# A change to a kernel

A Trainium2 kernel in Tile. Each change is traced through the code before it is run; then its result is given, and at the end why.

## The inputs

From the reference program:

~~~python
D_MODEL = 1024
BATCH = 1
SEQ = 1024
DEPTH = 1
CHUNK = 64
Q_BLOCK = 128
GMLP_BLOCK = 128
A_GROUPS = 4
A_GDIM = 64
A_WIDTH = A_GROUPS * A_GDIM
B_HEADS = 4
B_QK_DIM = 64
B_V_DIM = 2 * B_QK_DIM
B_WIDTH = B_HEADS * B_V_DIM
C_HEADS = 4
C_HEAD_DIM = 64
C_WIDTH = C_HEADS * C_HEAD_DIM
IDX_HEADS = 8
IDX_DIM = 32
TOPK_MAX = 256
MIX_WIDTH = A_WIDTH + B_WIDTH + C_WIDTH
FFN_HIDDEN = -(-8 * D_MODEL // (3 * 256)) * 256
OFF_A_U = 0
OFF_A_V = OFF_A_U + A_WIDTH
OFF_B_Q = OFF_A_V + A_WIDTH
OFF_B_K = OFF_B_Q + B_HEADS * 2 * B_QK_DIM
OFF_B_V = OFF_B_K + B_HEADS * 2 * B_QK_DIM
OFF_C_Q = OFF_B_V + B_WIDTH
OFF_C_K = OFF_C_Q + C_WIDTH
OFF_C_V = OFF_C_K + C_WIDTH
OFF_I_Q = OFF_C_V + C_WIDTH
OFF_I_K = OFF_I_Q + IDX_HEADS * IDX_DIM
OFF_I_W = OFF_I_K + IDX_DIM
IN_WIDTH = OFF_I_W + IDX_HEADS
DEEPNORM_ALPHA = (2 * DEPTH) ** 0.25
DEEPNORM_BETA = (8 * DEPTH) ** -0.25
LN_EPS = 1e-5
kernel_name = 'hybrid_gmlp_diffattn_dsa_deepnorm'
_drawn_inputs = setup_inputs
def setup_inputs(seed: int = 0) -> dict:
    key = jax.random.key(seed)
    ks = jax.random.split(key, 20)
    f32 = jnp.float32
    nrm = lambda k, shape: jax.random.normal(k, shape, dtype=f32)
    return {
        'x': nrm(ks[0], (BATCH, SEQ, D_MODEL)),
        'w_in': nrm(ks[1], (DEPTH, D_MODEL, IN_WIDTH)) * D_MODEL ** -0.5,
        'gmlp_w_s': nrm(ks[2], (DEPTH, A_GROUPS, GMLP_BLOCK, GMLP_BLOCK)) * GMLP_BLOCK ** -0.5,
        'gmlp_b_s': 1.0 + 0.1 * nrm(ks[3], (DEPTH, A_GROUPS, GMLP_BLOCK)),
        'gmlp_ln_g': 1.0 + 0.05 * nrm(ks[4], (DEPTH, A_GROUPS, A_GDIM)),
        'gmlp_ln_b': 0.02 * nrm(ks[5], (DEPTH, A_GROUPS, A_GDIM)),
        'lam_q1': 0.1 * nrm(ks[6], (DEPTH, B_QK_DIM)),
        'lam_k1': 0.1 * nrm(ks[7], (DEPTH, B_QK_DIM)),
        'lam_q2': 0.1 * nrm(ks[8], (DEPTH, B_QK_DIM)),
        'lam_k2': 0.1 * nrm(ks[9], (DEPTH, B_QK_DIM)),
        'diff_subln_g': 1.0 + 0.05 * nrm(ks[10], (DEPTH, B_V_DIM)),
        'w_out': nrm(ks[11], (DEPTH, MIX_WIDTH, D_MODEL)) * MIX_WIDTH ** -0.5 * DEEPNORM_BETA,
        'ln1_g': 1.0 + 0.05 * nrm(ks[12], (DEPTH, D_MODEL)),
        'ln1_b': 0.02 * nrm(ks[13], (DEPTH, D_MODEL)),
        'w_gu': nrm(ks[14], (DEPTH, D_MODEL, 2 * FFN_HIDDEN)) * D_MODEL ** -0.5,
        'w_down': nrm(ks[15], (DEPTH, FFN_HIDDEN, D_MODEL)) * FFN_HIDDEN ** -0.5 * DEEPNORM_BETA,
        'ln2_g': 1.0 + 0.05 * nrm(ks[16], (DEPTH, D_MODEL)),
        'ln2_b': 0.02 * nrm(ks[17], (DEPTH, D_MODEL)),
    }
def setup_inputs(seed=0):
    import zlib
    import numpy as np
    out = dict(_drawn_inputs(seed))
    spreads = {}
    factors = {'gmlp_b_s': 3.781,
     'gmlp_ln_g': 8.0,
     'gmlp_ln_b': 37.243,
     'lam_q1': 200.0,
     'lam_k1': 2.678,
     'lam_k2': 200.0,
     'diff_subln_g': 3.55,
     'ln2_b': 2.881}
    for name, (base, spread) in spreads.items():
        noise = np.random.default_rng([zlib.crc32(name.encode()), seed]).standard_normal(out[name].shape)
        drawn = base * np.exp(spread * noise) if base else spread * noise
        out[name] = jnp.asarray(drawn.astype(out[name].dtype))
    for name, factor in factors.items():
        out[name] = (out[name] * factor).astype(out[name].dtype)
    return out
~~~

## The kernel

This version passes the check below.

~~~python
import math
from contextlib import ExitStack
import concourse.bass as bass
import concourse.tile as tile
from concourse import mybir
from concourse.masks import make_identity
from concourse._compat import with_exitstack
F32 = mybir.dt.float32
F32R = mybir.dt.float32r
BF16 = mybir.dt.bfloat16
I32 = mybir.dt.int32
AF = mybir.ActivationFunctionType
OP = mybir.AluOpType
AX = mybir.AxisListType
P = 128
S = 1024
DM = 1024
NT = S // P
KC = DM // P
FF = 2816
NF = FF // P
G = 2
B_Q, B_K, B_V = 512, 1024, 1536
C_Q, C_K, C_V = 2048, 2304, 2560
I_Q, I_K, I_W = 2816, 3072, 3104
IN_W = 3112
NH = 4
SLOPES = [2.0 ** (-2.0 * (h + 1)) for h in range(NH)]
TOPK = 256
ALPHA = 2.0 ** 0.25
LAM_INIT = 0.8 - 0.6 * math.exp(0.0)
EPS = 1e-5
BIG = 3.0e38
GC = math.sqrt(2.0 / math.pi)
SEL_BLOCKS = [2, 3, 4, 5, 6, 7]
def pieces(n):
    r = []
    o = 0
    while o < n:
        w = min(512, n - o)
        r.append((o, max(w, 256)))
        o += w
    return r
@with_exitstack
def trunk(
    ctx: ExitStack,
    tc: tile.TileContext,
    x, w_in, w_s, b_s, a_g, a_b, lq1, lk1, lq2, lk2, sub_g,
    w_out, ln1_g, ln1_b, w_gu, w_down, ln2_g, ln2_b, out,
):
    nc = tc.nc
    x2 = x[0]
    win = w_in[0].rearrange("(k p) e -> p k e", p=P)
    wout = w_out[0].rearrange("(k p) d -> p k d", p=P)
    wgu = w_gu[0].rearrange("(k p) f -> p k f", p=P)
    wdn = w_down[0]
    pool = ctx.enter_context(tc.tile_pool(name="pool", bufs=1))
    psum = ctx.enter_context(tc.tile_pool(name="psum", bufs=2, space=bass.MemoryType.PSUM))
    dram = ctx.enter_context(tc.tile_pool(name="dram", bufs=1, space=bass.MemoryType.DRAM))
    def tl(tag, bufs, name, shape=(P, 1024), dt=F32):
        return pool.tile(list(shape), dt, tag=tag, bufs=bufs, name=name)
    def st(name, shape=(P, 1024), dt=F32R):
        return tl("st", 12, name, shape, dt)
    def pp(name, shape=(P, 1024), dt=F32):
        return tl("p", 4, name, shape, dt)
    def vt(name, shape=(P, 4, 256)):
        return tl("v", 3, name, shape)
    def big(name):
        return tl("big", 4, name, (P, KC, 512), F32R)
    def small(name, w=1, dt=F32, bufs=5):
        return pool.tile([P, w], dt, tag=f"s_{name}", bufs=bufs, name=name)
    def ps_mm(name):
        return psum.tile([P, 512], F32, tag="mm", bufs=2, name=name)
    def ps_tr(name):
        return psum.tile([P, 512], F32, tag="tr", bufs=2, name=name)
    def ps_qk(name):
        return psum.tile([P, 512], F32, tag="qk", bufs=3, name=name)
    def ps_av(name):
        return psum.tile([P, 512], F32, tag="av", bufs=1, name=name)
    def f(ap):
        return ap.bitcast(F32)
    V, A, GP = nc.vector, nc.scalar, nc.gpsimd
    def sub(eng, o, a, b):
        eng.tensor_tensor(o, a, b, OP.subtract)
    def rawload(src, name, shape):
        raw = tl("raw", 2, f"raw_{name}", shape)
        nc.sync.dma_start(raw, src)
        return raw
    def wsplit(raw, name, shape, lo_eng, hi=None, lo=None):
        if hi is None:
            hi = tl("hi", 3, f"hi_{name}", shape, F32R)
            lo = tl("lo", 3, f"lo_{name}", shape, F32R)
        if lo_eng is GP:
            GP.tensor_scalar(hi, raw, 1.0, 1.0, op0=OP.mult, op1=OP.mult)
        else:
            A.activation(hi, raw, AF.Copy)
        sub(lo_eng, lo, raw, f(hi))
        return hi, lo
    def wload(src, name, shape, lo_eng, hi=None, lo=None):
        return wsplit(rawload(src, name, shape), name, shape, lo_eng, hi, lo)
    def mm3(ps, lh, ll, rh, rl, first, last):
        nc.tensor.matmul(ps, lh, rh, start=first, stop=False)
        nc.tensor.matmul(ps, lh, rl, start=False, stop=False)
        nc.tensor.matmul(ps, ll, rh, start=False, stop=last)
    def row_bcast(vec, n):
        return bass.AP(tensor=vec.tensor, offset=vec.offset, ap=[[0, P], [1, n]])
    ident = pool.tile([P, P], F32, name="ident")
    make_identity(nc, ident)
    mhalf = pool.tile([P, 8], F32, name="mhalf")
    V.memset(mhalf, -0.5)
    def rsqrt(o, var, eps, w, pre=None):
        t = small(f"rv{w}", w)
        if pre is None:
            V.tensor_scalar(t, var, eps, None, op0=OP.add)
        else:
            V.tensor_scalar(t, var, pre, eps, op0=OP.mult, op1=OP.add)
        GP.tensor_tensor(o, t, mhalf[:, 0:w], OP.pow)
    xTh = [big(f"xTh{i}") for i in range(2)]
    xTl = [big(f"xTl{i}") for i in range(2)]
    def transpose_split(src, th, tl_, col, wide=False):
        for q in range(0, KC, 4):
            ps = (ps_qk if wide else ps_tr)("pst")
            for j in range(4):
                nc.tensor.transpose(ps[:, j * P:(j + 1) * P], src[:, (q + j) * P:(q + j + 1) * P], ident)
            v = ps.rearrange("p (a b) -> p a b", a=4)
            o = th[:, q:q + 4, col:col + P]
            A.activation(o, v, AF.Copy)
            sub(V, tl_[:, q:q + 4, col:col + P], v, f(o))
    MK = 72
    xr = []
    for t in range(NT):
        xr.append(st(f"x_{t}", dt=F32))
        nc.sync.dma_start(xr[t], x2[t * P:(t + 1) * P, :])
        if t == 3:
            riq = [rawload(win[:, :, I_Q:I_Q + P], "iq0", [P, KC, P])]
            rk = tl("raw", 2, "raw_ik", (P, KC, MK))
            nc.sync.dma_start(rk[:, :, 0:32], win[:, :, I_K:I_K + 32])
            nc.sync.dma_start(rk[:, :, 32:72], win[:, :, I_K:I_K + 40])
    for t in range(NT):
        transpose_split(xr[t], xTh[t // 4], xTl[t // 4], (t % 4) * P, t % 2 == 0)
    dist = tl("dist", 1, "dist")
    di = pp("di", dt=I32)
    GP.iota(di, pattern=[[-1, S]], base=896, channel_multiplier=1)
    dn = pp("dn")
    V.tensor_copy(dist, di)
    V.tensor_scalar(dn, dist, -1.0, None, op0=OP.mult)
    V.tensor_tensor(dist, dist, dn, OP.min)
    V.memset(dist[0:64, 960:1024], -BIG)
    def proj_t(wh, wl, m, half, w0=0, w=512):
        ps = ps_mm("psp")
        for k in range(KC):
            mm3(ps[0:m, w0:w0 + w], wh[:, k, 0:m], wl[:, k, 0:m],
                xTh[half][:, k, w0:w0 + w], xTl[half][:, k, w0:w0 + w], k == 0, k == KC - 1)
        return ps
    ikh, ikl = wsplit(rk, "ik", [P, KC, MK], GP)
    kst = st("kst")
    iwT = pp("iwT", (8, S))
    for half in range(2):
        ps = proj_t(ikh, ikl, MK, half)
        sl = slice(half * 512, half * 512 + 512)
        A.activation(kst[0:64, sl], ps[0:64], AF.Copy)
        sub(V, kst[64:128, sl], ps[0:64], f(kst[0:64, sl]))
        V.tensor_scalar(iwT[:, sl], ps[64:72], 0.0625, None, op0=OP.mult)
    iw = pool.tile([P, NT, 8], F32, name="iw")
    pw = ps_tr("psw")
    for t in range(NT):
        nc.tensor.transpose(pw[:, t * 8:(t + 1) * 8], iwT[:, t * P:(t + 1) * P], ident[0:8, 0:8])
    V.tensor_copy(iw, pw[:, 0:64].rearrange("p (a b) -> p a b", a=NT))
    qst = []
    for c in range(2):
        if c == 1:
            riq.append(rawload(win[:, :, I_Q + P:I_Q + 2 * P], "iq1", [P, KC, P]))
        wh, wl = wsplit(riq[c], f"iq{c}", [P, KC, P], GP)
        hq = st(f"hq{c}", (P, 768))
        lq = st(f"lq{c}", (P, 768))
        for half, w0, w in ((0, 256, 256), (1, 0, 512)):
            ps = proj_t(wh, wl, P, half, w0, w)
            o = half * 512 + w0 - 256
            A.activation(hq[:, o:o + w], ps[:, w0:w0 + w], AF.Copy)
            sub(V, lq[:, o:o + w], ps[:, w0:w0 + w], f(hq[:, o:o + w]))
        for j in range(4):
            q = st(f"qst{c}_{j}", (P, 768))
            for r in range(4):
                srct = hq if r % 2 == 0 else lq
                nc.sync.dma_start(f(q[32 * r:32 * r + 32, :]), f(srct[32 * j:32 * j + 32, :]))
            qst.append(q)
    lamv = []
    for nm, (a, b) in enumerate(((lq1, lk1), (lq2, lk2))):
        ta = pp("la", (P, 64))
        tb = pp("lb", (P, 64))
        nc.sync.dma_start(ta, row_bcast(a, 64))
        nc.sync.dma_start(tb, row_bcast(b, 64))
        V.tensor_tensor(ta, ta, tb, OP.mult)
        r = small(f"lr{nm}", 1, bufs=1)
        V.tensor_reduce(out=r, in_=ta, axis=AX.X, op=OP.add)
        A.activation(r, r, AF.Exp)
        lamv.append(r)
    neglam = small("neglam", 1, bufs=1)
    sub(V, neglam, lamv[1], lamv[0])
    V.tensor_scalar(neglam, neglam, LAM_INIT, None, op0=OP.subtract)
    subg = pool.tile([P, P], F32, name="subg")
    nc.sync.dma_start(subg, row_bcast(sub_g, P))
    V.tensor_scalar(subg, subg, 1.0 - LAM_INIT, None, op0=OP.mult)
    def proj_n(col, evac):
        ws = [wload(win[:, g * 4:(g + 1) * 4, col:col + 256], f"n{col}_{g}", [P, 4, 256], GP) for g in range(2)]
        yield
        for t in range(0, NT, 2):
            ps = ps_mm("psn")
            for r in range(2):
                sl = slice((t % 4 + r) * P, (t % 4 + r) * P + P)
                o = ps[:, 256 * r:256 * r + 256]
                for k in range(KC):
                    wh, wl = ws[k // 4]
                    mm3(o, xTh[t // 4][:, k, sl], xTl[t // 4][:, k, sl],
                        wh[:, k % 4], wl[:, k % 4], k == 0, k == KC - 1)
            evac(t, ps)
            yield
    def values(col, name, tiles):
        def ev(t, ps):
            v = ps.rearrange("p (a b) -> p a b", a=2)
            for m in range(2):
                if t == 0:
                    tiles.append(vt(f"{name}{m}", (P, NT, P)))
                A.activation(tiles[m][:, t:t + 2], v[:, :, m * P:m * P + P], AF.Copy)
        return proj_n(col, ev)
    mixd = [dram.tile([P, DM], F32, name=f"mixd{i}") for i in range(NT)]
    x1d = [dram.tile([P, DM], F32, name=f"x1d{i}") for i in range(NT)]
    sc_all = tl("sc", 1, "sc_all", (P, 4224))
    SC = {}
    o = 0
    for i in SEL_BLOCKS:
        SC[i] = sc_all[:, o:o + P * (i + 1)]
        o += P * (i + 1)
    def index():
      for i in SEL_BLOCKS:
        n = P * (i + 1)
        for h in range(8):
            r = pp("rl")
            for o, w in pieces(n):
                ps = ps_qk("psi")
                nc.tensor.matmul(ps[:, 0:w], qst[h][:, (i - 2) * P:(i - 1) * P], kst[:, o:o + w], start=True, stop=True)
                w = min(w, n - o)
                A.activation(r[:, o:o + w], ps[:, 0:w], AF.Relu)
            wcol = iw[:, i, h:h + 1]
            if h == 0:
                GP.tensor_scalar(SC[i], r[:, 0:n], wcol, 1.0, op0=OP.mult, op1=OP.mult)
            elif h == 1:
                GP.tensor_scalar(r[:, 0:n], r[:, 0:n], wcol, 1.0, op0=OP.mult, op1=OP.mult)
                GP.tensor_tensor(SC[i], SC[i], r[:, 0:n], OP.add)
            else:
                V.scalar_tensor_tensor(SC[i], r[:, 0:n], wcol, SC[i], op0=OP.mult, op1=OP.add)
            if h == 7:
                V.memset(SC[i][0:64, n - 64:n], -BIG)
            yield
    def gmlp():
        wsr = pp("wsr", (P, 4, P))
        nc.sync.dma_start(wsr, w_s[0].rearrange("g t s -> t g s"))
        gm = st("gm", dt=F32)
        wst = gm[:, 0:512].rearrange("p (g c) -> p g c", g=4)
        pt = ps_tr("psg")
        for g in range(4):
            nc.tensor.transpose(pt[:, g * P:(g + 1) * P], wsr[:, g], ident)
        V.tensor_copy(wst, pt.rearrange("p (a b) -> p a b", a=4))
        V.memset(wst[64:128, :, 0:64], 0.0)
        ga = gm[:, 512:1024].rearrange("p (g c) -> p g c", g=2)
        nc.sync.dma_start(ga[:, 0], row_bcast(a_g, 256))
        nc.sync.dma_start(ga[:, 1], row_bcast(a_b, 256))
        bs = small("bs", 4, bufs=1)
        with nc.allow_non_contiguous_dma("bias columns"):
            nc.sync.dma_start(bs, b_s[0].rearrange("g t -> t g"))
        def gelu2(ps):
            tt = st("g1", (P, 2, 512), F32)
            t0, t1 = tt[:, 0], tt[:, 1]
            A.activation(t0, ps, AF.Copy)
            A.activation(t1, t0, AF.Square)
            V.tensor_scalar(t1, t1, 0.044715 * GC, GC, op0=OP.mult, op1=OP.add)
            V.tensor_tensor(t1, t1, t0, OP.mult)
            A.activation(t1, t1, AF.Tanh)
            V.scalar_tensor_tensor(t1, t1, 1.0, t0, op0=OP.add, op1=OP.mult)
            return t0, t1
        sgs = [st(f"sg{q}", (P, 2, 512), F32) for q in range(2)]
        def q8(ap):
            return ap.rearrange("p (g c) -> p g c", g=8)
        def ev_v(t, ps):
            t0, t1 = gelu2(ps)
            mu = small("gmu", 8, bufs=2)
            va = small("gva", 8, bufs=2)
            rs = small("grs", 8, bufs=2)
            V.tensor_reduce(out=mu, in_=q8(t1), axis=AX.X, op=OP.add)
            V.tensor_scalar(mu, mu, 1.0 / 64, None, op0=OP.mult)
            V.tensor_tensor(q8(t1), q8(t1), mu[:, :, None].to_broadcast([P, 8, 64]), OP.subtract)
            A.activation(t0, t1, AF.Square)
            V.tensor_reduce(out=va, in_=q8(t0), axis=AX.X, op=OP.add)
            rsqrt(rs, va, 4.0 * EPS, 8, pre=1.0 / 64)
            V.tensor_tensor(q8(t1), q8(t1), rs[:, :, None].to_broadcast([P, 8, 64]), OP.mult)
            t2 = t1.rearrange("p (r c) -> p r c", r=2)
            GP.tensor_tensor(t2, t2, ga[:, 0:1].to_broadcast([P, 2, 256]), OP.mult)
            GP.tensor_tensor(t2, t2, ga[:, 1:2].to_broadcast([P, 2, 256]), OP.add)
            sg = ps_tr("sg")
            for r in range(2):
                for g in range(4):
                    o = 256 * r + 64 * g
                    nc.tensor.matmul(sg[:, o:o + 64], wst[:, g], t1[:, o:o + 64], start=True, stop=True)
            sd = sgs[t // 4][:, (t // 2) % 2]
            b4 = bs[:, None, :, None].to_broadcast([P, 2, 4, 64])
            V.tensor_tensor(sd.rearrange("p (r g c) -> p r g c", r=2, g=4), sg.rearrange("p (r g c) -> p r g c", r=2, g=4), b4, OP.add)
        gv = proj_n(256, ev_v)
        def ev_u(t, ps):
            t0, t1 = gelu2(ps)
            V.scalar_tensor_tensor(t1, t1, 0.5, sgs[t // 4][:, (t // 2) % 2], op0=OP.mult, op1=OP.mult)
            for r in range(2):
                nc.sync.dma_start(mixd[t + r][:, 0:256], t1[:, 256 * r:256 * r + 256])
        return gv, proj_n(0, ev_u)
    ACT_B = [5, 6, 7]
    DVE_B = [2, 3, 4]
    NB = 3
    keys = {}
    for e in "da":
        keys[e] = pool.tile([P, NB], I32, name=f"key_{e}")
        V.memset(keys[e], 0)
    lim = pool.tile([P, NB], F32, name="lim")
    for j, i in enumerate(ACT_B):
        V.memset(lim[:, j:j + 1], 2.0 * (TOPK - 0.25) - P * (i + 1))
    junk_d = pool.tile([P, P * (DVE_B[-1] + 1)], BF16, name="junk_d")
    junk_a = pool.tile([P, S], BF16, name="junk_a")
    def as_float(dst, k):
        t = small("bt", NB, I32, 2)
        V.tensor_scalar(t, k, 31, 0x7FFFFFFF, op0=OP.arith_shift_right, op1=OP.bitwise_and)
        V.scalar_tensor_tensor(dst, k, -1, t, op0=OP.bitwise_xor, op1=OP.bitwise_xor)
    zero = pool.tile([P, NB], I32, name="zero")
    V.memset(zero, 0)
    flips = {}
    def bisect(b, e):
        key = keys[e]
        cnt = small(f"cnt_{e}", NB, F32, 2)
        fl = small(f"fl_{e}", NB, I32, 2)
        if b == 31:
            cf = zero
        else:
            cf = small(f"cf_{e}", NB, I32, 2)
            V.scalar_tensor_tensor(cf, key, 1 << b, flips[e], op0=OP.bitwise_or, op1=OP.bitwise_xor)
        if e == "d":
            for j, i in enumerate(DVE_B):
                V.tensor_scalar(junk_d[:, 0:P * (i + 1)], SC[i], f(cf)[:, j:j + 1], None,
                                op0=OP.is_ge, op1=OP.add, accum_out=cnt[:, j:j + 1])
            V.tensor_scalar(fl, cnt, TOPK - 0.25, None, op0=OP.is_ge)
        else:
            for j, i in enumerate(ACT_B):
                A.activation(junk_a[:, 0:P * (i + 1)], SC[i], AF.Sign, bias=f(cf)[:, j:j + 1], accum_out=cnt[:, j:j + 1])
            V.tensor_tensor(fl, cnt, lim, OP.is_ge)
        V.scalar_tensor_tensor(key, fl, b, key, op0=OP.logical_shift_left, op1=OP.bitwise_or)
        if b == 31:
            m = pool.tile([P, NB], I32, name=f"flip_{e}")
            V.tensor_scalar(m, key, 31, 0x7FFFFFFF, op0=OP.arith_shift_right, op1=OP.bitwise_and)
            V.tensor_scalar(m, m, -1 if e == "d" else 0x7FFFFFFF, None, op0=OP.bitwise_xor)
            flips[e] = m
    def settle():
        key = keys["a"]
        lo = small("nlo", NB, I32, 1)
        hi = small("nhi", NB, I32, 1)
        ca = small("nca", NB, I32, 1)
        V.tensor_scalar(lo, key, 0xFFFF, None, op0=OP.bitwise_and)
        V.tensor_scalar(lo, lo, 1, None, op0=OP.add)
        V.tensor_scalar(hi, key, 16, 0xFFFF, op0=OP.logical_shift_right, op1=OP.bitwise_and)
        V.tensor_scalar(ca, lo, 16, None, op0=OP.logical_shift_right)
        V.tensor_tensor(hi, hi, ca, OP.add)
        V.tensor_scalar(lo, lo, 0xFFFF, None, op0=OP.bitwise_and)
        nxt = small("nxt", NB, I32, 1)
        V.scalar_tensor_tensor(nxt, hi, 16, lo, op0=OP.logical_shift_left, op1=OP.bitwise_or)
        cf = small("ncf", NB, I32, 1)
        as_float(cf, nxt)
        cnt = small("ncnt", NB, F32, 1)
        for j, i in enumerate(ACT_B):
            junk = pp("junk", dt=F32)
            V.tensor_scalar(junk[:, 0:P * (i + 1)], SC[i], f(cf)[:, j:j + 1], None,
                            op0=OP.is_ge, op1=OP.add, accum_out=cnt[:, j:j + 1])
        fl = small("nfl", NB, I32, 1)
        V.tensor_scalar(fl, cnt, TOPK - 0.25, None, op0=OP.is_ge)
        V.copy_predicated(key, fl, nxt)
    thrs = {}
    def select(i):
        e = "d" if i in DVE_B else "a"
        j = (DVE_B if e == "d" else ACT_B).index(i)
        if e not in thrs:
            thrs[e] = pool.tile([P, NB], I32, name=f"thr_{e}")
            as_float(thrs[e], keys[e])
        n = P * (i + 1)
        th = f(thrs[e])[:, j:j + 1]
        eq = pp("eq")[:, 0:n]
        cum = pp("cum")[:, 0:n]
        nj = small("need", bufs=2)
        V.tensor_scalar(eq, SC[i], th, None, op0=OP.is_gt, op1=OP.add, accum_out=nj)
        V.tensor_scalar(nj, nj, -1.0, float(TOPK), op0=OP.mult, op1=OP.add)
        V.tensor_scalar(eq, SC[i], th, None, op0=OP.is_equal)
        V.tensor_tensor_scan(cum, eq, eq, 0.0, OP.add, OP.bypass)
        V.scalar_tensor_tensor(eq, cum, nj, eq, op0=OP.is_gt, op1=OP.mult)
        V.scalar_tensor_tensor(eq, SC[i], th, eq, op0=OP.is_lt, op1=OP.add)
        V.scalar_tensor_tensor(SC[i], eq, -BIG, dist[:, S - n:S], op0=OP.mult, op1=OP.min)
    def q_stacks(col, scales, name, res):
        wh, wl = wload(win[:, :, col:col + P], name, [P, KC, P], GP)
        yield
        q0 = st(f"{name}_0")
        q1 = st(f"{name}_1")
        res += [q0, q1]
        for half in range(2):
            ps = proj_t(wh, wl, P, half)
            sl = slice(half * 512, half * 512 + 512)
            A.activation(q0[0:64, sl], ps[0:64], AF.Copy, scale=scales[0])
            A.activation(q1[64:128, sl], ps[64:128], AF.Copy, scale=scales[1])
            V.scalar_tensor_tensor(q0[64:128, sl], ps[0:64], scales[0], f(q0[0:64, sl]), op0=OP.mult, op1=OP.subtract)
            V.scalar_tensor_tensor(q1[0:64, sl], ps[64:128], scales[1], f(q1[64:128, sl]), op0=OP.mult, op1=OP.subtract)
            yield
    def k_stacks(col, name, rh, rl):
        wh, wl = wload(win[:, :, col:col + P], name, [P, KC, P], GP)
        yield
        kh = [st(f"{name}_h{m}") for m in range(2)]
        kl = [st(f"{name}_l{m}") for m in range(2)]
        rh += kh
        rl += kl
        for half in range(2):
            ps = proj_t(wh, wl, P, half)
            sl = slice(half * 512, half * 512 + 512)
            for m in range(2):
                a = slice(64 * m, 64 * m + 64)
                b = slice(64 - 64 * m, 128 - 64 * m)
                A.activation(kh[m][a, sl], ps[a], AF.Copy)
                sub(V, kl[m][a, sl], ps[a], f(kh[m][a, sl]))
                nc.sync.dma_start(f(kh[m][b, sl]), f(kh[m][a, sl]))
                nc.sync.dma_start(f(kl[m][b, sl]), f(kl[m][a, sl]))
            yield
    def softmax(i, q, kh, kl, bias, slope):
        n = P * (i + 1)
        p = pp("p")
        nm = None
        sm = small("sm")
        for o, w in pieces(n):
            ps = ps_qk("psq")
            nc.tensor.matmul(ps[:, 0:w], q[:, i * P:(i + 1) * P], kh[:, o:o + w], start=True, stop=False)
            nc.tensor.matmul(ps[:, 0:w], q[:, i * P:(i + 1) * P], kl[:, o:o + w], start=False, stop=True)
            w = min(w, n - o)
            prev = BIG if nm is None else nm
            nm = small(f"nm{o}")
            V.tensor_tensor_reduce(out=p[:, o:o + w], in0=ps[:, 0:w], in1=bias[:, o:o + w], scale=-slope, scalar=prev,
                                   op0=OP.add, op1=OP.min, accum_out=nm)
        A.activation(p[:, 0:n], p[:, 0:n], AF.Exp, bias=nm, scale=-1.0, accum_out=sm)
        return p, sm
    def attend(i, a, vsl, ps):
        nk = i + 1
        for j0 in range(0, nk, 4):
            jn = min(4, nk - j0)
            pt = ps_tr("psa")
            for j in range(jn):
                nc.tensor.transpose(pt[:, j * P:(j + 1) * P], a[:, (j0 + j) * P:(j0 + j + 1) * P], ident)
            at = tl("at", 3, "at", (P, 512))
            A.activation(at[:, 0:jn * P], pt[:, 0:jn * P], AF.Copy)
            for j in range(jn):
                nc.tensor.matmul(ps, at[:, j * P:(j + 1) * P], vsl(j0 + j), start=(j0 + j == 0), stop=(j0 + j == nk - 1))
    def diff_unit(h, i, qs, kh, kl, vb):
        n = P * (i + 1)
        bias = dist[:, S - n:S]
        p1, s1 = softmax(i, qs[0], kh[0], kl[0], bias, SLOPES[h])
        p2, s2 = softmax(i, qs[1], kh[1], kl[1], bias, SLOPES[h])
        r1, r2 = small("r1"), small("r2")
        V.reciprocal(r2, s2)
        V.scalar_tensor_tensor(r2, s1, neglam, r2, op0=OP.mult, op1=OP.mult)
        V.scalar_tensor_tensor(p1[:, 0:n], p2[:, 0:n], r2, p1[:, 0:n], op0=OP.mult, op1=OP.add)
        V.reciprocal(r1, s1)
        ps = ps_av("pso")
        attend(i, p1, lambda j: vb[:, j], ps[:, 0:P])
        ss = small("ss")
        A.activation(junk_a[:, 0:P], ps[:, 0:P], AF.Square, scale=r1, accum_out=ss)
        rs = small("rs")
        rsqrt(rs, ss, EPS, 1, pre=1.0 / P)
        V.tensor_tensor(rs, rs, r1, OP.mult)
        ob = tl("o", 2, "ob", (P, P))
        V.scalar_tensor_tensor(ob, ps[:, 0:P], rs, subg, op0=OP.mult, op1=OP.mult)
        nc.sync.dma_start(mixd[i][:, 256 + h * P:256 + (h + 1) * P], ob)
    bits = list(range(31, -1, -1))
    def bisect_steps(n):
        for _ in range(min(n, len(bits))):
            b = bits.pop(0)
            bisect(b, "a")
            bisect(b, "d")
            if not bits:
                settle()
    def run(gen, n=100):
        for _ in range(n):
            if next(gen, 0) == 0:
                break
    def stream(gens):
        gens = list(gens)
        for j, g in enumerate(gens):
            if j == 0:
                run(g, 1)
            k = 0
            for _ in g:
                k += 1
                if k == 1 and j + 1 < len(gens):
                    run(gens[j + 1], 1)
                yield
    def heads(qcol, kcol, scales, name):
        r = ([], [], [])
        return r, [q_stacks(qcol, scales, f"{name}q", r[0]), k_stacks(kcol, f"{name}k", r[1], r[2])]
    vb, vc = [[], []], []
    v01, v23, vcg = values(B_V, "vb0", vb[0]), values(B_V + 256, "vb2", vb[1]), values(C_V, "vc", vc)
    hb, gb = zip(*[heads(B_Q + h * P, B_K + h * P, [0.125 / SLOPES[h]] * 2, f"b{h}") for h in range(NH)])
    hc, gc = zip(*[heads(C_Q + c * P, C_K + c * P, [0.125 / SLOPES[2 * c], 0.125 / SLOPES[2 * c + 1]], f"c{c}")
                   for c in range(2)])
    ix = index()
    fill = stream([v01, *gb[0], *gb[1], *gb[2], v23, *gb[3], vcg, *gc[0]])
    for q in range(6):
        run(ix, 8)
        run(fill, 1)
    nfill = [6, 8, 4, 8]
    nstep = [10, 12, 7, 3]
    for h in range(NH):
        qs, kh, kl = hb[h]
        if h == 0:
            run(fill, 2)
            nfill[0] -= 2
        for i in range(NT):
            diff_unit(h, i, qs, kh, kl, vb[h // 2][h % 2])
            run(fill, nfill[h] * (i + 1) // NT - nfill[h] * i // NT)
            bisect_steps(nstep[h] * (i + 1) // NT - nstep[h] * i // NT)
            if h == 3 and i in (5, 6):
                select(i - 3)
    gv, gu = gmlp()
    fill = stream([gv, gu, *gc[1]])
    def dsa_pair(c, i):
        n = P * (i + 1)
        bias = SC[i] if i in SC else dist[:, S - n:S]
        oc = tl("o", 2, "oc", (P, P))
        q, kh, kl = hc[c]
        ps = ps_av("psc")
        for m in range(2):
            h = 2 * c + m
            p, r = softmax(i, q[m], kh[m], kl[m], bias, SLOPES[h])
            V.reciprocal(r, r)
            hs = slice(64 * m, 64 * m + 64)
            attend(i, p, lambda j: vc[c][:, j, hs], ps[:, hs])
            V.tensor_scalar(oc[:, hs], ps[:, hs], r, None, op0=OP.mult)
        nc.sync.dma_start(mixd[i][:, 768 + c * P:768 + (c + 1) * P], oc)
    def layer_norm(z, gt, bt, eps, add_eng, parts=1):
        stt = small("lst", 12, bufs=2)
        mv = small("lmv", 2, bufs=2)
        for q in range(2):
            V.bn_stats(stt[:, 6 * q:6 * q + 6], z[:, 512 * q:512 * q + 512])
        V.bn_aggr(mv, stt)
        rs = small("lrs", 1, bufs=2)
        rsqrt(rs, mv[:, 1:2], eps, 1)
        nb = small("lnb", 1, bufs=2)
        V.scalar_tensor_tensor(nb, mv[:, 0:1], -1.0, rs, op0=OP.mult, op1=OP.mult)
        w = DM // parts
        for q in range(parts):
            sl = slice(q * w, q * w + w)
            A.activation(z[:, sl], z[:, sl], AF.Identity, bias=nb, scale=rs)
            V.tensor_tensor(z[:, sl], z[:, sl], gt[:, sl], OP.mult)
            add_eng.tensor_tensor(z[:, sl], z[:, sl], bt[:, sl], OP.add)
            yield sl
    def load_gb(g, b, name, alloc):
        gt = alloc(f"{name}g")
        bt = alloc(f"{name}b")
        nc.sync.dma_start(gt, row_bcast(g, DM))
        nc.sync.dma_start(bt, row_bcast(b, DM))
        return gt, bt
    zs, ms = [None] * NT, [None] * NT
    wo = [[], []]
    x1Th, x1Tl = [None] * 2, [None] * 2
    def mix_in(t):
        mx = tl("raw", 2, "mx")
        nc.sync.dma_start(mx, mixd[t])
        nh, nl, shp = f"mTh{t}", f"mTl{t}", (P, KC, P)
        if t == 4:
            ms[t] = st(nh, shp), st(nl, shp)
        elif t == 3:
            ms[t] = pp(nh, shp, F32R), pp(nl, shp, F32R)
        else:
            ms[t] = tl("hi", 3, nh, shp, F32R), tl("lo", 3, nl, shp, F32R)
        transpose_split(mx, *ms[t], 0)
    def z_in(t):
        zs[t] = vt("z0", (P, DM)) if t == 0 else st(f"z{t}", dt=F32) if t < 3 else pp("z3") if t == 3 else zb[:, t - 4]
        A.dma_start(zs[t], x2[t * P:(t + 1) * P, :])
    def out_half(t, d):
        mh, ml = ms[t]
        ps = ps_mm("psz")
        for k in range(KC):
            wh, wl = wo[d][k // 2]
            mm3(ps, mh[:, k], ml[:, k], wh[:, k % 2], wl[:, k % 2], k == 0, k == KC - 1)
        zz = zs[t][:, d * 512:(d + 1) * 512]
        V.scalar_tensor_tensor(zz, zz, ALPHA, ps, op0=OP.mult, op1=OP.add)
    def finish1(t):
        run(layer_norm(zs[t], g1t, b1t, EPS, V))
        nc.sync.dma_start(x1d[t], zs[t])
        transpose_split(zs[t], x1Th[t // 4], x1Tl[t // 4], (t % 4) * P)
    for i in range(NT):
        dsa_pair(0, i)
        if i <= 3:
            select(i + 4)
        run(fill, 12 * (i + 1) // NT - 12 * i // NT)
    run(fill)
    x1Th[0], x1Tl[0] = big("x1Th0"), big("x1Tl0")
    w0h, w0l = big("wo0h"), big("wo0l")
    for g in range(4):
        sl = slice(2 * g, 2 * g + 2)
        wo[0].append(wload(wout[:, sl, 0:512], f"wo0_{g}", [P, 2, 512], GP, w0h[:, sl], w0l[:, sl]))
    for i in range(NT):
        dsa_pair(1, i)
        if 4 <= i <= 6:
            mix_in(i - 4)
            z_in(i - 4)
            out_half(i - 4, 0)
    g1t, b1t = load_gb(ln1_g, ln1_b, "ln1", lambda n: vt(n, (P, DM)))
    mix_in(3)
    z_in(3)
    out_half(3, 0)
    for g in range(4):
        sl = slice(2 * g, 2 * g + 2)
        wo[1].append(wload(wout[:, sl, 512:1024], f"wo1_{g}", [P, 2, 512], V,
                           st(f"wo1h_{g}", (P, 2, 512)), st(f"wo1l_{g}", (P, 2, 512))))
    zb = tl("sc", 1, "zb", (P, 4, DM))
    for t in range(4):
        z_in(t + 4)
        out_half(t, 1)
        mix_in(t + 4)
        finish1(t)
    for t in range(4, 8):
        out_half(t, 0)
    x1Th[1], x1Tl[1] = big("x1Th1"), big("x1Tl1")
    for t in range(4, 8):
        out_half(t, 1)
        finish1(t)
    ya = tl("sc", 1, "ya", (P, 4, DM))
    ys = [ya[:, t] for t in range(4)] + [vt(f"y{t}", (P, DM)) for t in range(4, 7)] + [tl("dist", 1, "y7")]
    for t in range(NT):
        nc.sync.dma_start(ys[t], x1d[t])
    def ffn_up(c):
        gh, gl = wload(wgu[:, :, c * P:(c + 1) * P], f"wg{c}", [P, KC, P], V)
        uh, ul = wload(wgu[:, :, FF + c * P:FF + (c + 1) * P], f"wu{c}", [P, KC, P], V)
        t = pp("silu")
        h = st("gh")
        l = st("gl")
        for half in range(2):
            hs = slice(half * 512, half * 512 + 512)
            pg = ps_qk("pg")
            for k in range(KC):
                mm3(pg, gh[:, k], gl[:, k], x1Th[half][:, k], x1Tl[half][:, k], k == 0, k == KC - 1)
            pu = ps_qk("pu")
            for k in range(KC):
                mm3(pu, uh[:, k], ul[:, k], x1Th[half][:, k], x1Tl[half][:, k], k == 0, k == KC - 1)
            th = t[:, hs]
            A.activation(th, pg, AF.Tanh, scale=0.5)
            V.scalar_tensor_tensor(th, th, 1.0, pg, op0=OP.add, op1=OP.mult)
            V.tensor_tensor(th, th, pu, OP.mult)
            A.activation(h[:, hs], th, AF.Copy)
            sub(V, l[:, hs], th, f(h[:, hs]))
        return h, l
    groups = [2] * 9 + [4]
    c0 = 0
    for g, gn in enumerate(groups):
        last = g == len(groups) - 1
        hs = [ffn_up(c0 + c) for c in range(gn)]
        if last:
            g2t, b2t = load_gb(ln2_g, ln2_b, "ln2", pp)
        ws = []
        for c in range(gn):
            src = wdn[(c0 + c) * P:(c0 + c + 1) * P, :]
            if last:
                ws.append(wload(src, f"wd{g}_{c}", [P, DM], V, st(f"wdh{c}"), st(f"wdl{c}")) if c % 2 else wload(src, f"wd{g}_{c}", [P, DM], V))
            else:
                ws.append(wload(src, f"wd{g}_{c}", [P, DM], V))
        c0 += gn
        for t in range(NT):
            sl = slice(t * P, t * P + P)
            for d in range(2):
                ps = (ps_mm if d == 0 else ps_tr)("psd")
                ds_ = slice(d * 512, d * 512 + 512)
                for c in range(gn):
                    mm3(ps, hs[c][0][:, sl], hs[c][1][:, sl], ws[c][0][:, ds_], ws[c][1][:, ds_], c == 0, c == gn - 1)
                if g == 0:
                    V.scalar_tensor_tensor(ys[t][:, ds_], ys[t][:, ds_], 2.0 * ALPHA, ps, op0=OP.mult, op1=OP.add)
                else:
                    V.tensor_tensor(ys[t][:, ds_], ys[t][:, ds_], ps, OP.add)
            if last:
                end = t == NT - 1
                for cs in layer_norm(ys[t], g2t, b2t, 4.0 * EPS, V if end else GP, 2 if end else 1):
                    nc.sync.dma_start(out[0, t * P:(t + 1) * P, cs], ys[t][:, cs])
_INS = ['x', 'w_in', 'gmlp_w_s', 'gmlp_b_s', 'gmlp_ln_g', 'gmlp_ln_b', 'lam_q1', 'lam_k1', 'lam_q2', 'lam_k2',
        'diff_subln_g', 'w_out', 'ln1_g', 'ln1_b', 'w_gu', 'w_down', 'ln2_g', 'ln2_b']
_OUTS = [((1, S, DM), 'float32')]
def kernel(**inputs):
    import numpy as _np
    import concourse.bacc as _bacc
    import concourse.tile as _tile
    from concourse import mybir as _mybir
    from concourse.bass_utils import run_bass_kernel_spmd as _run
    nc = _bacc.Bacc("TRN2", target_bir_lowering=False, num_devices=1)
    arrays, args = {}, []
    for name in _INS:
        a = _np.ascontiguousarray(inputs[name])
        arrays[f"in_{name}_dram"] = a
        args.append(nc.dram_tensor(f"in_{name}_dram", a.shape, _mybir.dt.from_np(a.dtype), kind="ExternalInput").ap())
    for i, (shape, dtype) in enumerate(_OUTS):
        dt = _mybir.dt.from_np(_np.dtype(dtype))
        args.append(nc.dram_tensor(f"out_{i}_dram", shape, dt, kind="ExternalOutput").ap())
    with _tile.TileContext(nc) as tc:
        trunk(tc, *args)
    r = _run(nc, [arrays], core_ids=[0])
    return r.results[0]["out_0_dram"]
~~~

## The check

Each version is built for the chip and then run in the instruction-level simulator with its race detector on. The run must end, and the outputs must be finite and agree with the reference within bounds. A version can fail by a data race, a semaphore race, a deadlock, NaN or inf, wrong values, a read of memory that it has not written, or a refusal by the build. The simulator fills memory that was never written with NaN and refuses most reads of bytes that still belong to an earlier tile. Tile gives a tile its slot at its first write; tiles of one tag take their slots in the order in which the code first writes them, while other ready work may be reordered; a deadlock over slots is found when the kernel is built.

## Change 1, to the kernel above

~~~diff
--- before.py
+++ after.py
@@ -60,9 +60,9 @@
     def tl(tag, bufs, name, shape=(P, 1024), dt=F32):
         return pool.tile(list(shape), dt, tag=tag, bufs=bufs, name=name)
     def st(name, shape=(P, 1024), dt=F32R):
-        return tl("st", 12, name, shape, dt)
+        return tl("st", 10, name, shape, dt)
     def pp(name, shape=(P, 1024), dt=F32):
-        return tl("p", 4, name, shape, dt)
+        return tl("p", 6, name, shape, dt)
     def vt(name, shape=(P, 4, 256)):
         return tl("v", 3, name, shape)
     def big(name):
@@ -243,10 +243,7 @@
                 A.activation(r[:, o:o + w], ps[:, 0:w], AF.Relu)
             wcol = iw[:, i, h:h + 1]
             if h == 0:
-                GP.tensor_scalar(SC[i], r[:, 0:n], wcol, 1.0, op0=OP.mult, op1=OP.mult)
-            elif h == 1:
-                GP.tensor_scalar(r[:, 0:n], r[:, 0:n], wcol, 1.0, op0=OP.mult, op1=OP.mult)
-                GP.tensor_tensor(SC[i], SC[i], r[:, 0:n], OP.add)
+                V.tensor_scalar(SC[i], r[:, 0:n], wcol, None, op0=OP.mult)
             else:
                 V.scalar_tensor_tensor(SC[i], r[:, 0:n], wcol, SC[i], op0=OP.mult, op1=OP.add)
             if h == 7:
@@ -414,9 +411,9 @@
         wh, wl = wload(win[:, :, col:col + P], name, [P, KC, P], GP)
         yield
         kh = [st(f"{name}_h{m}") for m in range(2)]
-        kl = [st(f"{name}_l{m}") for m in range(2)]
+        kl = st(f"{name}_l")
         rh += kh
-        rl += kl
+        rl += [kl[0:64], kl[64:128]]
         for half in range(2):
             ps = proj_t(wh, wl, P, half)
             sl = slice(half * 512, half * 512 + 512)
@@ -424,11 +421,10 @@
                 a = slice(64 * m, 64 * m + 64)
                 b = slice(64 - 64 * m, 128 - 64 * m)
                 A.activation(kh[m][a, sl], ps[a], AF.Copy)
-                sub(V, kl[m][a, sl], ps[a], f(kh[m][a, sl]))
+                sub(V, kl[a, sl], ps[a], f(kh[m][a, sl]))
                 nc.sync.dma_start(f(kh[m][b, sl]), f(kh[m][a, sl]))
-                nc.sync.dma_start(f(kl[m][b, sl]), f(kl[m][a, sl]))
             yield
-    def softmax(i, q, kh, kl, bias, slope):
+    def softmax(i, m, q, kh, kl, bias, slope):
         n = P * (i + 1)
         p = pp("p")
         nm = None
@@ -436,7 +432,7 @@
         for o, w in pieces(n):
             ps = ps_qk("psq")
             nc.tensor.matmul(ps[:, 0:w], q[:, i * P:(i + 1) * P], kh[:, o:o + w], start=True, stop=False)
-            nc.tensor.matmul(ps[:, 0:w], q[:, i * P:(i + 1) * P], kl[:, o:o + w], start=False, stop=True)
+            nc.tensor.matmul(ps[:, 0:w], q[64 * m:64 * m + 64, i * P:(i + 1) * P], kl[:, o:o + w], start=False, stop=True)
             w = min(w, n - o)
             prev = BIG if nm is None else nm
             nm = small(f"nm{o}")
@@ -458,8 +454,8 @@
     def diff_unit(h, i, qs, kh, kl, vb):
         n = P * (i + 1)
         bias = dist[:, S - n:S]
-        p1, s1 = softmax(i, qs[0], kh[0], kl[0], bias, SLOPES[h])
-        p2, s2 = softmax(i, qs[1], kh[1], kl[1], bias, SLOPES[h])
+        p1, s1 = softmax(i, 0, qs[0], kh[0], kl[0], bias, SLOPES[h])
+        p2, s2 = softmax(i, 1, qs[1], kh[1], kl[1], bias, SLOPES[h])
         r1, r2 = small("r1"), small("r2")
         V.reciprocal(r2, s2)
         V.scalar_tensor_tensor(r2, s1, neglam, r2, op0=OP.mult, op1=OP.mult)
@@ -534,7 +530,7 @@
         ps = ps_av("psc")
         for m in range(2):
             h = 2 * c + m
-            p, r = softmax(i, q[m], kh[m], kl[m], bias, SLOPES[h])
+            p, r = softmax(i, m, q[m], kh[m], kl[m], bias, SLOPES[h])
             V.reciprocal(r, r)
             hs = slice(64 * m, 64 * m + 64)
             attend(i, p, lambda j: vc[c][:, j, hs], ps[:, hs])
~~~

### Trace

1. The hunks in order.
 - `st`: tag "st" goes from 12 to 10 slots; `pp`: tag "p" goes from 4 to 6. Each slot is at most 1024 four-byte elements per partition.
 - `index`: heads 0 and 1 leave GpSimd; head 0 becomes `V.tensor_scalar(SC[i], r[:, 0:n], wcol, None, op0=OP.mult)`, and head 1 joins the `scalar_tensor_tensor` branch.
 - `k_stacks`: two `kl` tiles become one, with `rl += [kl[0:64], kl[64:128]]`.
 - `k_stacks` loop: the subtraction writes `kl[a, sl]`, and the DMA duplicating `kl` is removed.
 - `softmax`: gains `m`; the second matmul takes `q[64 * m:64 * m + 64, ...]` against the half-height `kl`.
 - `diff_unit` and `dsa_pair`: pass 0, 1 and `m`.

2. Space. "st" loses 2 × 4096 = 8192 bytes per partition and "p" gains 2 × 4096 = 8192. The net is zero, so the build meets no new space limit.

3. Index on VectorE. For i = 2, n = 384: head 0 writes `SC[2]` whole before head 1 reads it, both on VectorE. `wcol` is a [P, 1] fp32 column of `iw`, written by `V.tensor_copy(iw, ...)`. Could the removed GpSimd work have been the only writer? No: `h == 0` still writes all n columns. The value is a sum over the same eight products.

4. The `kl` algebra. In `q_stacks`, `q0[0:64]` is the rounded query of the first half and `q0[64:128]` its residual; `q1[64:128]` is the rounded query of the second half and `q1[0:64]` its residual. `kh[m]` holds its half in both partition halves, by activation and DMA. The first matmul gives rounded and residual query times rounded key. The second, for m = 0, reads partitions 0–63 of `q0` and `kl`: rounded query times key residual. For m = 1 it reads partitions 64–127 of `q1` and `kl`: again rounded query times residual of its own half. Only residual times residual is dropped, a second-order term.

5. Writers and placement. Is every byte of `kl` written? For half 0, m = 0 writes partitions 0–63 of columns 0–511 and m = 1 writes 64–127; half 1 does the rest. Both matmul operands start at partition 0, or both at 64, which the Trainium skill's TensorE page allows as row positions. The 64-row matmul follows a 128-row one into the same bank; the later one uses rows the earlier also uses. The PSUM page forbids simultaneous access from different row tiles; it also states that matmuls start and complete in program order. No clear fault is shown here.

6. Slots of "st" at the start. The first writes in code order are `x_0` to `x_7` (8), `kst` (9), `hq0` (10), `lq0` (11), `qst0_0..3`, `hq1`, `lq1`, `qst1_0..3`. `lq0` is the first to need a reused slot, and gets one after `x_0` is transposed. The x tiles have no reader after `transpose_split`, so all eight leave. `hq0` and `lq0` leave after the DMAs that fill `qst0_3`.

7. The second trip, c = 1. How many tiles are live when `qst1_3` wants its first write?
 - `kst`: read by every matmul in `index`, so live: 1.
 - `qst0_0..3`: read as `qst[h]` for h = 0..3 in every block to i = 7: 5.
 - `hq1`, `lq1`: sources of `nc.sync.dma_start(f(q[32 * r:32 * r + 32, :]), f(srct[32 * j:32 * j + 32, :]))` for j = 0..3. At j = 3 they are still to be read: 7.
 - `qst1_0..2`: read by `index` as heads 4 to 6: 10.
 
 `qst1_3` makes 11. The former 12 slots held it; 10 do not.

8. Could any of the ten leave first? `hq1` and `lq1` end with the DMAs into `qst1_3` itself, which wait for the slot. `kst` and `qst[0]` end with block i = 7. Could the scheduler run blocks ahead, so that `qst0_0` is finished before `qst1_3` exists? Block i = 2, head 7, takes a `ps_qk` tile whose first write is the matmul on `qst[7]`, which is `qst1_3`. Tiles of tag "qk" are first written in code order, so block 3's head-0 tile comes after it, and so do all of block 7's. Head 7 waits on `qst1_3`, so none of the other nine leaves either. The cycle is closed: slot for `qst1_3`, release of `qst0_*`, block 7, block 2 head 7, `qst1_3`.

9. Does the `k_stacks` saving help there? It removes one "st" tile per head, but no head has allocated any at that point; `q_stacks` and `k_stacks` tiles are written later in code order. The saving comes too late.

10. Steady heads. Each head now holds 2 + 2 + 1 = 5 tiles, so the current and the next head hold 10, exactly the bound. That count by itself fits.

11. The output phase. Before `finish1(0)`, `z1` and `z2` are `st`, and the four `wo1h` and four `wo1l` make 10. Then `mix_in(4)` asks for two more, `mTh4` and `mTl4`, making 12. `z1` leaves only after the transposes in `finish1(1)`, which take "tr" banks; the two "tr" banks are already taken in code order by `mix_in(4)`, whose evacuation goes to the missing tiles. The `wo1` tiles are used to t = 7, and `out_half(4, 1)` itself needs `mTh4`. That is a second cycle of the same kind.

12. Weighing. The arithmetic of the shared `kl`, the partition halves and the VectorE index path hold up. The slot cut does not: 11 live tiles are needed against 10 at `qst1_3`, on every schedule that keeps first-write order, and a later point needs 12. The forecast is a deadlock over "st" slots, found while the kernel is built, met first at `qst1_3`.

Verdict before the run: it deadlocks (chance of passing: 3 in 100).

### Result

The version deadlocked.

~~~text
DeadlockException: Deadlock detected!
Tile zb_6346 (needed by I-6347, InstDMACopy from kernel.py::578) is waiting for a slot of tag 'sc' of pool 'pool' (bufs=1); all of that tag's slots are held by sc_all_488.
Tile qst1_3_445 (needed by I-446, InstDMACopy from kernel.py::185) is waiting for a slot of tag 'st' of pool 'pool' (bufs=10); all of that tag's slots are held by hq1_374, kst_219, lq1_375, qst0_0_348, qst0_1_353, qst0_2_358, qst0_3_363, qst1_0_430, qst1_1_435, qst1_2_440.
Tile psp_1136 (needed by I-1137, InstMatmult from kernel.py::102) is waiting for a slot of tag 'mm' of pool 'psum' (bufs=2); all of that tag's slots are held by psp_1004, psp_1104.
Tile hi_b2q_1700 (needed by I-1702, InstTensorScalarPtr from kernel.py::94) is waiting for a slot of tag 'hi' of pool 'pool' (bufs=3); all of that tag's slots are held by hi_b0k_1035, hi_b1k_1335, hi_b1q_1169.
Tile raw_n1792_0_2209 (needed by I-2210, InstDMACopy from kernel.py::87) is waiting for a slot of tag 'raw' of pool 'pool' (bufs=2); all of that tag's slots are held by raw_b2k_2004, raw_b2q_1698.
If the tiles on a line above must be live at the same time, raise bufs= for their tag or give some of them another tag.
  line 701, in kernel: with _tile.TileContext(nc) as tc:
~~~

## Trying a fix

Steps 7 and 8 found it: `qst1_3_445` lacks an 'st' slot, bufs=10 being held by the ten named tiles. Step 11 holds too; the last group's 8 + 4 also exceeds 10. `st` caused it; moving these tiles to "p" keeps both bounds.

~~~diff
--- before.py
+++ after.py
@@ -172,6 +172,6 @@
             riq.append(rawload(win[:, :, I_Q + P:I_Q + 2 * P], "iq1", [P, KC, P]))
         wh, wl = wsplit(riq[c], f"iq{c}", [P, KC, P], GP)
-        hq = st(f"hq{c}", (P, 768))
-        lq = st(f"lq{c}", (P, 768))
+        hq = pp(f"hq{c}", (P, 768), F32R)
+        lq = pp(f"lq{c}", (P, 768), F32R)
         for half, w0, w in ((0, 256, 256), (1, 0, 512)):
             ps = proj_t(wh, wl, P, half, w0, w)
@@ -567,7 +567,5 @@
         nc.sync.dma_start(mx, mixd[t])
         nh, nl, shp = f"mTh{t}", f"mTl{t}", (P, KC, P)
-        if t == 4:
-            ms[t] = st(nh, shp), st(nl, shp)
-        elif t == 3:
+        if t in (3, 4):
             ms[t] = pp(nh, shp, F32R), pp(nl, shp, F32R)
         else:
@@ -662,5 +660,5 @@
             src = wdn[(c0 + c) * P:(c0 + c + 1) * P, :]
             if last:
-                ws.append(wload(src, f"wd{g}_{c}", [P, DM], V, st(f"wdh{c}"), st(f"wdl{c}")) if c % 2 else wload(src, f"wd{g}_{c}", [P, DM], V))
+                ws.append(wload(src, f"wd{g}_{c}", [P, DM], V, pp(f"wdh{c}", dt=F32R), pp(f"wdl{c}", dt=F32R)) if c % 2 else wload(src, f"wd{g}_{c}", [P, DM], V))
             else:
                 ws.append(wload(src, f"wd{g}_{c}", [P, DM], V))
~~~

"st" now peaks at 9 in the index, 10 with `wo1`, and 8 in the last group; "p" holds 5 with `mTh4`, then 6 with `g2t`, `b2t` and four weights. No space is added. `b0q_1` would be an eleventh, but it can wait for block 7, which does not need it. The 64-row matmuls at partition 64, never yet run, are the remaining risk. Chance of passing: 80 in 100.

The patched version passed the check.

The pass confirms that the build now orders every instruction and that the outputs agree; the patched version was not run on a chip. It cures the fault and keeps "st" at 10, "p" at 6 and the shared `kl`. No run tested the `mTh4` and `wdh` hunks alone. The forecast's "peaks at 9 in the index" is false: with `b0q_0` it is 10. With `mTh4` and in the last group, the relocated tiles take up "p" slots that the change added.

## Why change 1 failed

A tile whose first write finds every slot of its tag held waits for a release; if each holder's last use lies behind that write, no order exists. That tiles of one tag are first written in code order comes from the check's description, and it is what keeps a later `index` block from running ahead. Before the change, 12 slots held the eleven tiles of the index phase and the twelve of the two later phases.

On a chip. The build stops while the instructions are being ordered, so no program exists and nothing reaches a chip.

The trace in hindsight. Steps 7 and 8 decided it: their count and their cycle through `index` hold.

Step 11 recounts to 2 + 8 + 2 = 12 against 10. No run showed it, because the build stopped with an earlier tile of the tag still waiting. The trace leaves out a third place: in the last FFN group the eight `gh` and `gl` tiles and the four `wdh` and `wdl` tiles also make 12 against 10. The patched version moves two tiles at the one place and four at the other to "p", which leaves 10 and 8 on "st".

The first result settled the "st" doubt only. The `kl` algebra of steps 4 and 5 and the VectorE index path first ran in the patched version, and its outputs agree with the reference.

To carry over. When a change lowers the `bufs` of a tag, count the live tiles at every phase that uses the tag, copy sources included, and not only at the phase where the change saves a tile.
